# A change to a kernel

A Trainium2 kernel in raw Bass. Each change is traced through the code before it is run; then its result is given, and at the end why.

## The inputs

From the reference program:

~~~python
D_MODEL = 1024
BATCH = 1
SEQ = 512
DEPTH = 1
DEC_BATCH = 8
DEC_SEQ = 4
PAST_LEN = 1024
PAGE_SIZE = 128
D_A = D_MODEL // 2
G_A = 4
C_G = D_A // G_A
CHUNK = 128
HEAD_DIM = 64
H_G = 8
GROUPS = ((128, 1), (512, 4), (2048, 16))
N_GROUPS = 3
N_HEADS_B = H_G * N_GROUPS
D_QKV = N_HEADS_B * HEAD_DIM
D_B_OUT = H_G * HEAD_DIM
N_KEYS = 129
SUB_BLOCK = 128
ROT_DIM = HEAD_DIM // 4
ROPE_THETA = 500000.0
D_FF = 4 * D_MODEL
D_PLE = 256
D_IN = 2 * D_A + 3 * D_QKV + 2 * D_MODEL
EPS = 1e-6
NEG = -1e30
kernel_name = "gated_gmlp_dilated_attn_decoder_step"
_drawn_inputs = setup_inputs
def setup_inputs(seed: int = 0) -> dict:
    key = jax.random.key(seed)
    ks = jax.random.split(key, 32)
    f32 = jnp.float32
    def nrm(k, shape, scale=1.0):
        return jax.random.normal(k, shape, f32) * scale
    def gain(k, shape):
        return 1.0 + 0.05 * jax.random.normal(k, shape, f32)
    out = {
        "x_prompt": nrm(ks[0], (BATCH, SEQ, D_MODEL)),
        "x_sample": nrm(ks[1], (DEC_BATCH, DEC_SEQ, D_MODEL)),
        "p_prompt": nrm(ks[2], (DEPTH, BATCH, SEQ, D_PLE)),
        "p_sample": nrm(ks[3], (DEPTH, DEC_BATCH, DEC_SEQ, D_PLE)),
        "cache_kv_w128": nrm(ks[4], (DEPTH, DEC_BATCH, 2, min(GROUPS[0][0], PAST_LEN), H_G, HEAD_DIM)),
        "cache_kv_w512": nrm(ks[5], (DEPTH, DEC_BATCH, 2, min(GROUPS[1][0], PAST_LEN), H_G, HEAD_DIM)),
        "cache_kv_w2048": nrm(ks[6], (DEPTH, DEC_BATCH, 2, min(GROUPS[2][0], PAST_LEN), H_G, HEAD_DIM)),
        "g_mix": gain(ks[7], (DEPTH, D_MODEL)),
        "w_in": nrm(ks[8], (DEPTH, D_MODEL, D_IN), D_MODEL ** -0.5),
        "g_v": gain(ks[9], (DEPTH, D_A)),
        "w_s": nrm(ks[10], (DEPTH, G_A, CHUNK, CHUNK), CHUNK ** -0.5),
        "b_s": 1.0 + 0.1 * nrm(ks[11], (DEPTH, G_A, CHUNK)),
        "g_q": gain(ks[12], (DEPTH, HEAD_DIM)),
        "g_k": gain(ks[13], (DEPTH, HEAD_DIM)),
        "w_oa": nrm(ks[14], (DEPTH, D_A, D_MODEL), D_A ** -0.5),
        "w_ob": nrm(ks[15], (DEPTH, D_B_OUT, D_MODEL), D_B_OUT ** -0.5),
        "w_o": nrm(ks[16], (DEPTH, D_MODEL, D_MODEL), D_MODEL ** -0.5),
        "g_ffn": gain(ks[17], (DEPTH, D_MODEL)),
        "w_ff1": nrm(ks[18], (DEPTH, D_MODEL, D_FF), D_MODEL ** -0.5),
        "w_ff2": nrm(ks[19], (DEPTH, D_FF, D_MODEL), D_FF ** -0.5),
        "g_ple": gain(ks[20], (DEPTH, D_MODEL)),
        "w_ple_gate": nrm(ks[21], (DEPTH, D_MODEL, D_MODEL), D_MODEL ** -0.5),
        "w_ple_proj": nrm(ks[22], (DEPTH, D_PLE, D_MODEL), D_PLE ** -0.5),
    }
    return out
def setup_inputs(seed=0):
    import zlib
    import numpy as np
    out = dict(_drawn_inputs(seed))
    spreads = {}
    factors = {'g_q': 8.0, 'g_ple': 23.658}
    for name, (base, spread) in spreads.items():
        noise = np.random.default_rng([zlib.crc32(name.encode()), seed]).standard_normal(out[name].shape)
        drawn = base * np.exp(spread * noise) if base else spread * noise
        out[name] = __import__('jax').numpy.asarray(drawn.astype(out[name].dtype))
    for name, factor in factors.items():
        out[name] = (out[name] * factor).astype(out[name].dtype)
    return out
~~~

## The kernel

This version passes the check below. Parts that the changes do not touch are left out, as marked.

~~~python
import numpy as np
import concourse.bass as bass
from concourse import mybir
from contextlib import ExitStack
F32, F32R, BF16 = mybir.dt.float32, mybir.dt.float32r, mybir.dt.bfloat16
ALU, ACT, AX = mybir.AluOpType, mybir.ActivationFunctionType, mybir.AxisListType
D, SEQ, NB, T = 1024, 512, 8, 4
NS = NB * T
NT = SEQ + NS
HALF = NT // 2
H, HD, NG = 8, 64, 3
WIN = (128, 512, 1024)
# ... lines 13 to 18 left out
PANELS = []
for _g in range(NG):
    for _kind in ("q", "k", "v"):
        PANELS += [(_kind, _g, 0), (_kind, _g, 1)]
PANELS += [("va", 0, 0), ("va", 0, 1), ("u", 0, 0), ("u", 0, 1)]
PANELS += [("ga", 0, 0), ("ga", 0, 1), ("oa", 0, 0), ("ga", 0, 2), ("ga", 0, 3), ("oa", 0, 1)]
PANELS += [("gb", 0, i) for i in range(4)] + [("ob", 0, 0), ("ob", 0, 1)]
PANELS += [("wo", 0, i) for i in range(4)] + [("pj", 0, 0)]
P_FF = len(PANELS)
NATURAL = ("k", "q", "v", "va")
COLS = {"oa": 512, "ob": 512, "pj": 1024}
UNITS = []
for _p, (_kind, _g, _i) in enumerate(PANELS):
    _n = 3 if _kind in NATURAL else COLS.get(_kind, 256) // 128
    UNITS += [(_p, _kind, _g, _i, _s) for _s in range(_n)]
U_FF = len(UNITS)
NFF = 4
FF_PANELS, FF_UNITS = 8, 16
P_PG, U_PG = P_FF + NFF * FF_PANELS, U_FF + NFF * FF_UNITS
STAGED = [k not in ("v", "ga", "gb", "pj") for (_, k, _, _, _) in UNITS]
UNIT = {}
for _u, (_p, _kind, _g, _i, _s) in enumerate(UNITS):
    UNIT[_kind, _i * (COLS.get(_kind, 256) // 128) + _s if _kind not in NATURAL else (_g, _i, _s)] = _u
SQ_KINDS = ("k", "q", "va", "u")
def sq_count(u):
    return sum(1 for x in UNITS[:u + 1] if x[1] in SQ_KINDS)
GELU = [u for u in range(U_FF) if UNITS[u][1] in ("va", "u")]
def zc(u):
    return sum(STAGED[:u + 1]) + max(0, u + 1 - U_FF)
def panel_end(p):
    if p < P_FF:
        return max(u for u in range(U_FF) if UNITS[u][0] == p) + 1
    return U_FF + 2 * (p - P_FF + 1)
def kqn(u):
    return sum(1 for x in UNITS[:u] if x[1] in ("k", "q"))
# ... lines 54 to 59 stand in the diff
def paired(j):
    return PIECES[j][0] < 2
def score_bank(j):
    return j % 2 if paired(j) else 0
NEXT_IN_BANK = {j: next((x for x in range(j + 1, len(PIECES)) if score_bank(x) == score_bank(j)), None) for j in range(len(PIECES))}
MASKED_BY_ACT = [x for x in NEXT_IN_BANK.values() if x is not None]
KEYS = (32, 32, 16)
CHUNKS = []
for _g in range(NG):
    for _kind in ("keys", "values"):
        CHUNKS += [(_kind, _g, _j, 2) for _j in range(0, KEYS[_g], 2)] + [(_kind, _g, KEYS[_g], 1)]
NCH = len(CHUNKS)
RING = 5
CHUNKS_IN_SLOT = ("000000000002203112002102012102212213002103003002112111"
                  "103113122110000001131100121213200000000000")
CHUNKS_AT = {_s: int(_n) for _s, _n in enumerate(CHUNKS_IN_SLOT)}
CH_SLOT = [_s for _s in sorted(CHUNKS_AT) for _ in range(CHUNKS_AT[_s])]
assert len(CH_SLOT) == NCH, (len(CH_SLOT), NCH)
CH_AT = {}
for _n, _s in enumerate(CH_SLOT):
    CH_AT.setdefault(_s, []).append(_n)
CH_FIRST = {(k, g): [c[:2] for c in CHUNKS].index((k, g)) for k in ("keys", "values") for g in range(NG)}
CH_LAST = {(k, g): max(n for n, c in enumerate(CHUNKS) if c[:2] == (k, g)) for k in ("keys", "values") for g in range(NG)}
KEYS_END = [CH_SLOT[CH_LAST["keys", g]] for g in range(NG)]
VALUES_END = CH_SLOT[CH_LAST["values", NG - 1]]
def kind_count(n):
    return sum(1 for c in CHUNKS[:n + 1] if c[0] == CHUNKS[n][0])
# ... lines 87 to 143 left out
def small_steps(s):
    t, sc = TJOBS.get(s, []), [x for x in SJOBS.get(s, []) if not (paired(x[1]) and x[1] % 2)]
# ... lines 146 to 151 left out
def build(nc, t):
    ctx = ExitStack()
    with ctx:
        base = (nc.sbuf_base + 31) // 32 * 32
        A_H = 0
        A_W = A_H + 2 * KD * NT * 4
# ... lines 158 to 175 left out
        w_hi = sb("w_hi", [128, 2, 2048], F32R, A_W + 8192)
        w_lo = sb("w_lo", [128, 2, 2048], F32R, A_W + 8192 + 16384)
# ... lines 178 to 236 left out
        gk_b = sb("gk_b", [128, HD], F32, A_K + 3712)
        gcol = sb("gcol", [128, 3, KD], F32, A_K + 3968)
        mhalf = sb("mhalf", [128, 32], F32, A_K + 4064)
        st = sb("st", [128, 2, 32], F32, A_K + 4192)
        al = sb("al", [128, NG, 32], F32, A_K + 4448)
        mx = sb("mx", [128, 32], F32, A_K + 4832)
        rot = sb("rot", [128, 8, 16], F32, A_K + 4960)
        rot2 = sb("rot2", [128, 8, 16], F32, A_K + 5472)
        tril = sb("tril", [128, 128], F32, A_K + 5984)
        same_b = sb("same_b", [128, NS], F32, A_K + 6496)[NG * NS:128]
        kmask = sb("kmask", [128, 8], F32, A_K + 6624)
        fold = sb("fold", [128, 160], F32, A_K + 6656)
        mm = sb("mm", [8, NS], F32, A_K + 7296)
        fs = sb("fs", [128, 256], F32, A_K - 1024)[NS:2 * NS]
        mt, mx8 = Sn[0:H, 0:128], Sn[0:H, 128:256]
        assert base + ends[0] <= nc.sbuf_usable_end, (base + ends[0], nc.sbuf_usable_end)
        def pb(name, shape):
            return ctx.enter_context(nc.psum_tensor(name, shape, F32))
        gm = pb("gm", [128, 4, 512])
        psS = pb("psS", [128, 512])
        psT = pb("psT", [128, 2, 512])
        psO = pb("psO", [128, 512])
        def sem(name):
# ... lines 260 to 265 stand in the diff
        lo_rows = sem("lo_rows")
        fin_ready = sem("fin_ready")
        fin_stored = [sem("fin_stored0"), sem("fin_stored1"), sem("heads_stored")]
        gelu_arg, gelu_tanh = sem("gelu_arg"), sem("gelu_tanh")
        v_stored = [sem(f"v_stored{g}") for g in range(NG)]
        vn_stored, v_residues = [sem(f"vn_stored{g}") for g in range(NG)], sem("v_residues")
        t_ready, t_out, s_ready, max_ready = sem("t_ready"), sem("t_out"), sem("s_ready"), sem("max_ready")
        mask_written = sem("mask_written")
        exp_done, pv_ready, o_out = sem("exp_done"), sem("pv_ready"), sem("o_out")
        o_moved = sem("o_moved")
        chunk_landed = [sem(f"chunk_landed{r}") for r in range(RING)]
        late_landed = [sem(f"late_landed{r}") for r in range(RING)]
        q_landed, keys_used, values_used = sem("q_landed"), sem("keys_used"), sem("values_used")
        cache_copied = sem("cache_copied")
        MERGED = {UNIT["ob", m]: m for m in range(KD)}
        smp_masked, smp_exp, smp_den = sem("smp_masked"), sem("smp_exp"), sem("smp_den")
        top_row, top_all, top_exp, den_all, acc_ready = sem("top_row"), sem("top_all"), sem("top_exp"), sem("den_all"), sem("acc_ready")
        va_sq, va_rstd, va_done, va_stored = sem("va_sq"), sem("va_rstd"), sem("va_done"), sem("va_stored")
        mix_done, ab_hi, ab_lo = sem("mix_done"), sem("ab_hi"), sem("ab_lo")
        al_arg, al_exp, o1_scaled, b_ready = sem("al_arg"), sem("al_exp"), sem("o1_scaled"), sem("b_ready")
        ws_done, ws_rows = sem("ws_done"), sem("ws_rows")
        ident_in, gx_in, x_tile_in = sem("ident_in"), sem("gx_in"), [sem(f"x_tile_in{a}") for a in range(5)]
        const_in, const2_in, x_sq, x_rstd, x_scaled = sem("const_in"), sem("const2_in"), sem("x_sq"), sem("x_rstd"), sem("x_scaled")
        xt_ready = sem("xt_ready")
        h_hi_done, h_lo_done = sem("h_hi_done"), sem("h_lo_done")
        x2_in, p_in = sem("x2_in"), sem("p_in")
        xsq, ss_done, hid_hi, hid_lo = sem("xsq"), sem("ss_done"), sem("hid_hi"), sem("hid_lo")
        n_sum, n_ms, n_pow, n_diag, gate_tanh = (sem("n_sum"), sem("n_ms"), sem("n_pow"), sem("n_diag"), sem("gate_tanh"))
        zeroed, y_nat, y_stored = sem("zeroed"), sem("y_nat"), sem("y_stored")
        dve_step, pool_step, act_step = sem("dve_step"), sem("pool_step"), sem("act_step")
        def wview(p, hh, j=None):
            if j is not None:
                if p < 4:
                    w, r0, c0 = t["w_ff1"], 0, j * 1024 + p * 256
                    v = w.rearrange("(k p) n -> p k n", p=128)
                else:
                    v = t["w_ff2"].rearrange("(k p) n -> p k n", p=128)
                    r0, c0 = j * 8, (p - 4) * 256
                return v[:, bass.ds(r0 + 4 * hh, 4), bass.ds(c0, 256)]
            if p >= P_PG:
                kind, g, i = "pg", 0, p - P_PG
            else:
                kind, g, i = PANELS[p]
            name, c0 = {"k": ("w_in", 2 * DA + QKV + g * 512 + i * 256), "q": ("w_in", 2 * DA + g * 512 + i * 256),
                        "v": ("w_in", 2 * DA + 2 * QKV + g * 512 + i * 256), "va": ("w_in", DA + i * 256), "u": ("w_in", i * 256),
                        "ga": ("w_in", 2 * DA + 3 * QKV + i * 256), "gb": ("w_in", 2 * DA + 3 * QKV + D + i * 256),
                        "oa": ("w_oa", i * 512), "ob": ("w_ob", i * 512), "wo": ("w_o", i * 256),
                        "pj": ("w_ple_proj", 0), "pg": ("w_ple_gate", i * 256)}[kind]
            n = COLS.get(kind, 256)
            nk = 1024 // n
            return t[name].rearrange("(k p) n -> p k n", p=128)[:, hh * nk:(hh + 1) * nk, c0:c0 + n]
# ... lines 317 to 322 left out
        def chunk_loads(n):
            kind, g, j, nk = CHUNKS[n]
            x, r = (0 if kind == "keys" else 1), n % RING
            out = []
            if nk == 1:
# ... lines 328 to 340 left out
        def chunk_count(n):
            return sum(16 * len(chunk_loads(x)) for x in range(n % RING, n + 1, RING) if (CHUNKS[x][1] == 2) == (CHUNKS[n][1] == 2))
# ... lines 343 to 348 left out
            if UNITS[u][1] in ("k", "q") and stores_heads(u):
                FIN_STORES[kqn(u) % 3] += 16
        def fin_count(n):
            return sum(16 for u in range(U_FF) if UNITS[u][1] in ("k", "q") and stores_heads(u) and kqn(u) <= n and kqn(u) % 3 == n % 3)
        def wait_heads(engine, kind, g):
            for i in range(2):
                n = kqn(UNIT[kind, (g, i, 2)])
                engine.wait_ge(fin_stored[n % 3], fin_count(n))
        def s_bank(j):
            return gm[:, 3] if score_bank(j) else psS[:]
        def mask_of(j):
            g, _, pair = PIECES[j]
            return bc(masks[:, 2 + g], 1, 4) if g else bc(masks[:, 2:4], 1, 2) if pair else masks[:, 0:4]
        def x_bank(a, half):
            if a in (0, 3):
                return psT[:, half]
            if a == 1:
                return (psS, psO)[half][:]
            return gm[:, 2 + half]
        block = ctx.enter_context(nc.Block())
        @block.sync
        def _(sp):
# ... lines 371 to 378 stand in the diff
                kind, g, j, nk = CHUNKS[n]
                if n >= RING:
                    sp.wait_ge(keys_used if CHUNKS[n - RING][0] == "keys" else values_used, kind_count(n - RING))
                if nk == 1 and kind == "keys":
                    wait_heads(sp, "k", g)
                if nk == 1 and kind == "values":
                    sp.wait_ge(vn_stored[g], 16 * 2)
                for dst, src in chunk_loads(n):
                    sp.dma_start(dst, src).then_inc(chunk_landed[n % RING], 16)
            def load_queries(g):
                wait_heads(sp, "q", g)
                if g:
                    sp.wait_ge(keys_used, kind_count(CH_LAST["keys", g - 1]))
                src = q_rows[g].rearrange("(b t) f -> b t f", t=T)
                for tt in range(T):
                    sp.dma_start(Qb[tt:128:T], bc(src[:, tt], 1, 4)).then_inc(q_landed, 16)
            for a in range(2):
                sp.dma_start(xn[:, a], t["x_prompt"][128 * a:128 * a + 128]).then_inc(x_tile_in[a], 16)
            load_panel(0)
            for a in range(2, 4):
                sp.dma_start(xn[:, a], t["x_prompt"][128 * a:128 * a + 128]).then_inc(x_tile_in[a], 16)
            sp.dma_start(xs[:], t["x_sample"]).then_inc(x_tile_in[4], 16)
# ... lines 401 to 404 left out
            for s in range(SLOTS):
                p, kind, g, i, sub = UNITS[s]
                if sub == 0 and p + 1 < len(PANELS):
# ... lines 408 to 450 left out
            def hidden_group(j, final=False):
                for q in range(FF_PANELS):
                    load_panel(q, j, j * FF_PANELS + (P_FF + q))
            with sp.Fori(0, NFF - 1) as j:
                hidden_group(j)
            hidden_group(NFF - 1, final=True)
            for i in range(4):
                load_panel(P_PG + i, None, P_PG + i)
            sp.wait_ge(cache_copied, 16 * (64 + 32 + 16))
            for x in range(3):
                sp.wait_ge(fin_stored[x], FIN_STORES[x])
            for g in range(NG):
                sp.wait_ge(v_stored[g], V_STORES[g])
            for g in range(NG):
                sp.wait_ge(vn_stored[g], 16 * 2)
            sp.wait_ge(va_stored, 16 * 2)
            sp.wait_ge(y_stored, 16 * 4)
        @block.scalar
        def _(act):
            steps = [0]
            def link(ins):
                steps[0] += 1
                ins.then_inc(act_step, 1)
                act.wait_ge(act_step, steps[0])
            def split_hi(pp, r, free):
                for hh in range(2):
                    act.wait_ge(w_landed[hh], (pp + 1) * 16)
# ... lines 478 to 483 stand in the diff
                    act.wait_ge(z_used, n - 2)
                    prev = [x for x in range(u) if zc(x) == n - 2 and STAGED[x]][0]
                    if UNITS[prev][1] in ("k", "q"):
                        act.wait_ge(ssq_ready, kqn(prev) + 1)
                return (n - 1) % 2
            def evacuate(u):
                p, kind, g, i, sub = UNITS[u]
                act.wait_ge(unit_ready, u + 1)
                if kind in NATURAL:
                    rows = 128 if sub < 2 else NS
                    n = 512 if sub < 2 else 256
                    src = gm[0:rows, u % 3, 0:n]
                else:
                    src = gm[:, 2 * (u % 2):2 * (u % 2) + 2, 0:HALF]
                def two(ap):
                    return ap.rearrange("p (n c) -> p n c", n=2)
                if kind in ("k", "q", "va"):
                    r = stage_slot(u)
                    if sub == 2:
                        nc.scalar.copy(sq[0:NS, r, 256:512], gm[NS:2 * NS, u % 3, 0:256]).then_inc(lo_rows, 1)
                    else:
                        nc.scalar.activation(sq[:, r, 0:n], src, ACT.Square,
                                             scale=GELU_A ** 0.5 if kind == "va" else HD ** -0.5).then_inc(sq_ready, 1)
                        nc.scalar.copy(z[:, r, 0:n], src).then_inc(unit_out, 1)
                elif kind == "u":
# ... lines 509 to 511 left out
                elif kind == "v":
# ... lines 513 to 522 left out
                    cols = slice(256 * i, 256 * i + 256)
                    if sub < 2 and g > 0:
                        for x in range(2 * sub, 2 * sub + 2):
                            dst = t[f"kvp{g}"][1, 128 * x:128 * x + 128, cols].rearrange("p (h d) -> p h d", h=4)
                            act.dma_start(dst, V[g % 2][:, x, 4 * i:4 * i + 4, 0:HD]).then_inc(v_stored[g], 16)
                    elif sub == 1:
                        dst = t["kvp0"][1, :, cols].rearrange("i (h d) -> i h d", h=4)
                        act.dma_start(dst, V[0][:, 3, 4 * i:4 * i + 4, 0:HD]).then_inc(v_stored[g], 16)
                elif kind in ("ga", "gb"):
# ... lines 532 to 547 left out
                elif kind == "pj":
# ... lines 549 to 559 left out
            def gelu_tanh_of(u):
                _, kind, _, _, sub = UNITS[u]
                act.wait_ge(gelu_arg, GELU.index(u) + 1)
# ... lines 563 to 570 left out
            def merged_hi(m):
                act.wait_ge(z_used, zc(UNIT["ob", m]))
                nc.scalar.mul(h_hi[:, m], mA[:, m], 0.5).then_inc(h_hi_done, 1)
# ... lines 574 to 581 left out
            def take_transposes(job):
# ... lines 583 to 586 left out
                if kind == "qk":
# ... lines 588 to 598 left out
                    if qk == "k":
                        act.wait_ge(fin_ready, kqn(u) + 1)
                        f = fin[:, sub]
                        cols = slice(256 * i, 256 * i + 256)
                        done = fin_stored[sub]
                        if g == 0:
                            if sub == 1:
                                act.dma_start(t["kvp0"][0, :, cols], f[:, 256:512]).then_inc(done, 16)
                        else:
                            dst = t[f"kvp{g}"][0, :, cols].rearrange("(b p) f -> p b f", p=128)[:, 2 * sub:2 * sub + 2]
                            act.dma_start(dst, f.rearrange("p (a f) -> p a f", a=2)).then_inc(done, 16)
                elif kind == "pt":
# ... lines 611 to 615 left out
                elif kind == "ws":
                    nc.scalar.copy(wsT[:], src.rearrange("p (g n) -> p g n", g=4)).then_inc(t_out, 1)
                elif kind == "m1":
                    nc.scalar.copy(mt, src[0:H, 0:128]).then_inc(t_out, 1)
                elif kind == "m2":
                    nc.scalar.copy(sm[:, 5], src[:, 0:H]).then_inc(t_out, 1)
                elif kind == "ds":
                    nc.scalar.copy(sm[:, 6], src[:, 0:H]).then_inc(t_out, 1)
                elif kind == "sb":
# ... lines 625 to 627 left out
                elif kind == "mix":
# ... lines 629 to 633 left out
                elif kind == "mixs":
                    act.wait_ge(mix_done, 3)
                    nc.scalar.copy(sq[:, 0, 0:4 * NS], src[:, 0:4 * NS]).then_inc(t_out, 1)
                elif kind == "bt":
# ... lines 638 to 642 left out
                elif kind == "x":
                    k = job[1]
                    nc.scalar.copy(xT[:, k, 0:SEQ], src).then_inc(t_out, 1)
                elif kind == "xs":
                    nc.scalar.copy(xT[:, :, SEQ:NT], src[:, 0:KD * NS].rearrange("p (k n) -> p k n", k=KD)).then_inc(t_out, 1)
                elif kind == "p":
# ... lines 649 to 652 left out
                elif kind == "ps":
# ... lines 654 to 670 left out
            def store_sample_heads(u):
# ... lines 672 to 674 left out
                cols = slice(256 * i, 256 * i + 256)
                dst = t[f"kvs{g}"][:, 0, WIN[g] - T:WIN[g], cols] if qk == "k" else q_rows[g, :, cols]
# ... lines 677 to 705 left out
            for s in range(SLOTS):
# ... lines 707 to 724 left out
                for job in TJOBS.get(s, []):
                    take_transposes(job)
                if s - 1 in KEYS_END:
                    g_ = KEYS_END.index(s - 1)
# ... lines 729 to 735 left out
                for job in SJOBS.get(s, []):
# ... lines 737 to 755 left out
                if s == 62:
# ... lines 757 to 760 left out
                    for a in range(5):
                        src = va[:, a] if a < 4 else vas
                        rows = slice(0, 128) if a < 4 else slice(NG * NS, 128)
# ... lines 764 to 777 left out
            def take_y(m):
# ... lines 779 to 782 left out
                if m % 4 == 3:
                    cols = slice(128 * (m - 3), 128 * (m + 1))
                    act.wait_ge(y_nat, m + 1)
                    act.wait_ge(t_out, n + 1)
                    act.dma_start(t["y_prompt"].rearrange("(b p) d -> p b d", p=128)[:, :, cols], xn[:, :, cols]).then_inc(y_stored, 16)
                    act.dma_start(t["y_sample"][:, cols], xs[:, cols]).then_inc(y_stored, 16)
            def hidden_group(j, final=False):
                for q in range(FF_PANELS):
                    pp = j * FF_PANELS + (P_FF + q)
                    split_hi(pp + 1, (P_FF + q + 1) % 2, j * FF_UNITS + (U_FF + 2 * q))
                    for sub in range(2):
# ... lines 794 to 807 left out
                        elif final:
# ... lines 809 to 828 left out
        def _(pe):
            def small_step(s, n):
# ... lines 831 to 833 left out
                elif kind == "scores":
# ... lines 835 to 850 left out
            def natural_unit(u):
# ... lines 852 to 855 left out
                for x in range(2 if sub < 2 else 1):
                    if u < 2:
                        pe.wait_ge(h_lo_done, 4 * u + 2 * x + 2)
                    for k in range(KD):
                        if sub < 2:
                            tile = slice(128 * (2 * sub + x), 128 * (2 * sub + x) + 128)
                            lh, ll = h_hi[:, k, tile], h_lo[:, k, tile]
                            out = gm[:, u % 3, n * x:n * x + n]
                        wh, wl = w_hi[:, r, k * n:k * n + n], w_lo[:, r, k * n:k * n + n]
# ... lines 865 to 871 left out
                            both, out = hs[k // 4][:, k % 4], gm[0:2 * NS, u % 3, 0:n]
                            nc.tensor.matmul(out, both, wh, start=k == 0, stop=False)
                            last = nc.tensor.matmul(out, both, wl, start=False, stop=k == KD - 1)
                        if x * KD + k < (2 if sub < 2 else 1) * KD - 1:
                            between(u, x * KD + k, (2 if sub < 2 else 1) * KD)
                last.then_inc(unit_ready, 1)
                return last
            def block_unit(r, n, c0, nk, b2, rh, rl, k0=0, wait_k=None, u=0):
                for k in range(nk):
                    if wait_k is not None:
                        pe.wait_ge(*wait_k(k))
                    wh = w_hi[:, r, k * n + c0:k * n + c0 + 128]
                    wl = w_lo[:, r, k * n + c0:k * n + c0 + 128]
                    for w, x, first, end in ((wh, rh, k == 0, False), (wh, rl, False, False), (wl, rh, False, k == nk - 1)):
                        for half in range(2):
                            last = nc.tensor.matmul(gm[:, 2 * b2 + half, 0:HALF], w, x[:, k0 + k, half * HALF:(half + 1) * HALF],
                                                    start=first, stop=end)
                    if k < nk - 1:
                        between(u, k, nk)
                last.then_inc(unit_ready, 1)
                return last
            def unit(u):
# ... lines 894 to 900 stand in the diff
                    b2 = u % 2
                    pe.wait_ge(unit_out, u if UNITS[u - 1][1] in NATURAL else u - 1)
                    n = COLS.get(kind, 256)
                    r = p % 2
                    if kind in ("u", "ga", "gb"):
                        last = block_unit(r, n, 128 * sub, KD, b2, h_hi, h_lo, u=u)
                    elif kind in ("oa", "ob"):
                        k0 = 0 if kind == "oa" else 4
                        pe.wait_ge(ab_lo, 4 if kind == "oa" else 9)
                        last = block_unit(r, n, 128 * sub, 4, b2, x2_hi, x2_lo, k0, u=u)
                    elif kind == "wo":
                        wk = (lambda k: (h_lo_done, KD + 1 + k + 1)) if (i, sub) == (0, 0) else None
                        last = block_unit(r, n, 128 * sub, KD, b2, h_hi, h_lo, 0, wk, u)
                    elif kind == "pj":
                        pe.wait_ge(h_lo_done, HP + 3)
                        last = block_unit(r, n, 128 * sub, 2, b2, pT_hi, pT_lo)
            def t_bank(job):
                n = TINDEX[job]
                if n >= 2:
                    pe.wait_ge(t_out, n - 1)
                return psT[:, n % 2]
            def x_transposes(a):
                pe.wait_ge(x_scaled, a + 1)
# ... lines 924 to 936 left out
            def transposes(job):
# ... lines 938 to 946 left out
                elif kind == "xs":
                    for k in range(KD):
                        last = tr(out[:, NS * k:NS * k + NS], xs[:, 128 * k:128 * k + 128], ident[0:NS, 0:NS])
                elif kind == "p":
# ... lines 951 to 954 left out
                elif kind == "ps":
                    for k in range(2):
                        last = tr(out[:, NS * k:NS * k + NS], pns[:, 128 * k:128 * k + 128], ident[0:NS, 0:NS])
                elif kind == "qk":
# ... lines 959 to 966 left out
                elif kind == "pt":
# ... lines 968 to 973 left out
                elif kind == "ws":
# ... lines 975 to 977 left out
                elif kind == "m1":
                    pe.wait_ge(smp_masked, NG)
                    last = tr(out[0:H, 0:128], sm[:, 0], ident[:])
                elif kind == "m2":
                    pe.wait_ge(top_row, 1)
                    last = tr(out[:, 0:H], mx8, ident[0:H, 0:H])
                elif kind == "ds":
                    pe.wait_ge(den_all, 1)
                    last = nc.tensor.matmul(out[:, 0:H], fold[:, 0:128], sm[:, 2], start=True, stop=True)
                elif kind == "sb":
# ... lines 988 to 991 left out
                elif kind == "mix":
# ... lines 993 to 997 left out
                elif kind == "mixs":
# ... lines 999 to 1002 left out
                elif kind == "bt":
# ... lines 1004 to 1008 left out
            def scores(job):
# ... lines 1010 to 1015 left out
                for jj in both:
                    if jj in MASKED_BY_ACT:
                        pe.wait_ge(mask_written, MASKED_BY_ACT.index(jj) + 1)
                    else:
                        nc.tensor.matmul(s_bank(jj), identb[:], mask_of(jj), start=True, stop=False, skip_group_check=True)
                if g:
                    blocks = [(128 * a, slice(128 * a, 128 * a + 128), slice(128 * a, 128 * a + 128)) for a in range(4)]
                else:
                    blocks = []
                    for x in range(2):
                        for y in range(2):
                            b = 2 * pair + x
                            if b - 1 + y >= 0:
                                blocks.append((256 * x + 128 * y, slice(128 * b, 128 * b + 128), slice(128 * (b - 1 + y), 128 * (b + y))))
                for at, qs, ks in blocks:
                    for jj in both:
                        hd = PIECES[jj][1]
                        rows, c = slice(64 * (hd % 2), 64 * (hd % 2) + 64), hd // 2
# ... lines 1034 to 1074 left out
                    nc.tensor.transpose(psT[:, n % 2, 128 * a:128 * a + 128], xT[:, m, 128 * a:128 * a + 128], ident[:])
                if m >= 1:
                    pe.wait_ge(y_nat, m)
                nc.tensor.transpose(psO[0:NS, 0:128], xT[:, m, SEQ:NT], ident[:]).then_inc(t_ready, 1)
            def busy(n):
                for _ in range(n):
                    nc.tensor.matmul(gm[:, 3, 0:128], ones[:], ones[:], start=True, stop=True)
            pe.wait_ge(zeroed, 1)
            busy(22)
            pe.wait_ge(ident_in, 16)
            x_transposes(0)
            x_transposes(1)
            busy(8)
            for s in range(SLOTS):
                if s == UNIT["wo", 0]:
                    for n in range(len(STEPS[s - 1])):
                        small_step(s - 1, n)
                unit(s)
                if s == UNIT["pj", 3]:
                    norm_sum(0)
                if s == UNIT["pj", 7]:
                    norm_spread(0)
            def hidden_group(j, final=False):
# ... lines 1098 to 1104 stand in the diff
                        pe.wait_ge(unit_out, u - 1)
                        if q < 4:
                            wk = (lambda k: (h_lo_done, HP + 3 + k + 1)) if uu == 0 else None
                            last = block_unit((P_FF + q) % 2, 256, 128 * sub, KD, uu % 2, h_hi, h_lo, 0, wk)
                        else:
                            wk = (lambda k: (hid_lo, j * KD + (k + 1))) if uu == 8 else None
                            last = block_unit((P_FF + q) % 2, 256, 128 * sub, KD, uu % 2, x2_hi, x2_lo, 0, wk)
            with pe.Fori(0, NFF - 1) as j:
                hidden_group(j)
            hidden_group(NFF - 1, final=True)
# ... lines 1115 to 1121 stand in the diff
                    pe.wait_ge(unit_out, u - 1)
                    wk = (lambda k: (h_lo_done, HP + 3 + KD + k + 1)) if m == 0 else None
                    last = block_unit(pp % 2, 256, 128 * sub, KD, u % 2, h_hi, h_lo, 0, wk, u)
                    if m >= 2:
                        y_transposes(m - 2)
            y_transposes(KD - 2)
            y_transposes(KD - 1)
        @block.vector
        def _(dve):
            steps = [0]
            vec = nc.vector
            def link(ins):
                steps[0] += 1
                ins.then_inc(dve_step, 1)
                dve.wait_ge(dve_step, steps[0])
            def split_lo(pp, r):
                for hh in range(2):
                    dve.wait_ge(w_hi_done, pp * 2 + (hh + 1))
                    cols = slice(hh * 1024, hh * 1024 + 1024)
                    vec.tensor_tensor(w_lo[:, r, cols], w_raw[:, hh], w_hi[:, r, cols].bitcast(F32),
                                      ALU.subtract).then_inc(w_lo_done, 1)
            def shape_kq(u):
                sub = UNITS[u][4]
                return (128, 2) if sub < 2 else (NS, 1)
            def heads_rows(u):
                return slice(0, 128) if UNITS[u][4] < 2 else slice(NS, 2 * NS)
# ... lines 1148 to 1150 left out
            def sum_squares(u):
# ... lines 1152 to 1155 left out
                vec.tensor_reduce(st[at, 1, 16 + 8 * (n % 2):16 + 8 * (n % 2) + 4 * nt],
                                  sq[0:rows, r, 0:256 * nt].rearrange("p (h d) -> p h d", d=HD), AX.X, ALU.add).then_inc(ssq_ready, 1)
            def rotate_heads(u):
# ... lines 1159 to 1186 left out
                link(vec.tensor_tensor(fv[:, :, :, 0:16], a, b, ALU.add))
# ... lines 1188 to 1193 left out
            def join_samples(u):
                _, kind, g, i, sub = UNITS[u]
                r = (zc(u) - 1) % 2
                dve.wait_ge(lo_rows, sum(x[1] in NATURAL and x[4] == 2 for x in UNITS[:u + 1]))
# ... lines 1198 to 1201 left out
                vec.tensor_tensor(dst, gm[0:NS, u % 3, 0:256], lo, ALU.add).then_inc(unit_out, 1)
# ... lines 1203 to 1205 left out
            def gelu_inner(u):
# ... lines 1207 to 1210 left out
                vec.scalar_tensor_tensor(out=sq[0:rows, r, 0:n], in0=sq[0:rows, r, 0:n], scalar=1.0, in1=z[0:rows, r, 0:n],
                                         op0=ALU.add, op1=ALU.mult).then_inc(gelu_arg, 1)
            def gelu_outer(u):
# ... lines 1214 to 1216 left out
                dve.wait_ge(gelu_tanh, GELU.index(u) + 1)
                if GELU.index(u) == 0:
# ... lines 1219 to 1221 left out
                elif sub < 2:
# ... lines 1223 to 1226 left out
                vec.scalar_tensor_tensor(out=dst, in0=th, scalar=1.0, in1=zz, op0=ALU.add, op1=ALU.mult).then_inc(z_used, 1)
# ... lines 1228 to 1242 left out
            def take_keys(n):
                _, g, j, nk = CHUNKS[n]
                c = kv[:, n % RING, 0:nk]
                dve.wait_ge(landed(n), chunk_count(n))
                dve.wait_ge(q_landed, 16 * T * (g + 1))
                link(vec.tensor_tensor(c, c, bc(Qb[:], 1, nk), ALU.mult))
                vec.tensor_reduce(sc[:, j:j + nk], heads(c), AX.X, ALU.add).then_inc(keys_used, 1)
            def mask_weights(g):
# ... lines 1251 to 1253 left out
                if g == 0:
                    link(vec.tensor_tensor(sc[:, 0:T - 1], sc[:, 0:T - 1], bc(kmask[:, 0:T - 1], 2, H), ALU.add))
                link(vec.tensor_tensor(sc[:, n - 1], sc[:, n - 1], bc(kmask[:, 3 + (g > 0)], 1, H), ALU.add))
# ... lines 1257 to 1265 left out
            def sum_weights(g):
# ... lines 1267 to 1269 left out
                if g == 0:
                    link(vec.tensor_reduce(sm[:, 2], v, AX.X, ALU.add))
                else:
                    link(vec.tensor_reduce(sm[:, 3], v, AX.X, ALU.add))
                    link(vec.tensor_tensor(sm[:, 2], sm[:, 2], sm[:, 4], ALU.mult))
                    link(vec.tensor_tensor(sm[:, 2], sm[:, 2], sm[:, 3], ALU.add))
                    dve.wait_ge(values_used, kind_count(CH_LAST["values", g - 1]))
                    link(vec.tensor_tensor(heads(acc[:]), heads(acc[:]), bc(bc(sm[:, 4], 1, 2), 3, HD), ALU.mult))
            def take_values(n):
                _, g, j, nk = CHUNKS[n]
                c = kv[:, n % RING, 0:nk]
                first = n == CH_FIRST["values", 0]
                dve.wait_ge(landed(n), chunk_count(n))
                out = vec.tensor_tensor(heads(acc[:] if first else c), heads(c), bc(sc[:, j:j + nk], 3, HD), ALU.mult)
                if first:
                    out.then_inc(values_used, 1)
                else:
                    link(out)
                    dve.wait_ge(values_used, kind_count(n) - 1)
                    vec.tensor_tensor(acc[:, 0:nk], acc[:, 0:nk], c, ALU.add).then_inc(values_used, 1)
            def flat(O):
                return O[:].rearrange("p a h d -> p (a h) d")
            def add_to_x(m, zslot):
                vec.tensor_tensor(xT[:, m], xT[:, m], z[:, zslot], ALU.add).then_inc(z_used, 1)
            def norm_mean(n):
                dve.wait_ge(n_sum, 2 * n + 1)
                link(vec.tensor_scalar(st[:, 0, 16:20], psO[:, 0:4], 1.0 / D, EPS, ALU.mult, ALU.add))
                vec.tensor_scalar(st[0:NS, 0, 20:21], psO[0:NS, 4:5], 1.0 / D, EPS, ALU.mult, ALU.add).then_inc(n_ms, 1)
# ... lines 1298 to 1323 left out
            def tile_lo(a):
                for half in range(2):
                    dve.wait_ge(h_hi_done, 2 * a + half + 1)
                    at = (slice(None), slice(4 * half, 4 * half + 4), slice(128 * a, 128 * a + 128))
# ... lines 1328 to 1345 left out
            for s in range(SLOTS):
# ... lines 1347 to 1351 left out
                if sub == 0 and kind not in NATURAL:
# ... lines 1353 to 1375 left out
                if s == 65:
                    for gg in range(4):
                        dve.wait_ge(t_out, TINDEX[("mix", gg)] + 1)
                        v = sq[:, gg % 2, 0:SEQ].rearrange("p (c n) -> p c n", c=4)
                        link(vec.tensor_tensor(v, v, bc(bs_b[:, gg], 1, 4), ALU.add))
# ... lines 1381 to 1384 left out
                    link(vec.tensor_tensor(v, v, bc(bs_b[:, :, 0:T], 2, NB), ALU.add))
# ... lines 1386 to 1393 left out
                if s == 67:
# ... lines 1395 to 1400 left out
                    link(vec.tensor_tensor(o0, o0, o2, ALU.add))
                if s == 69:
                    dve.wait_ge(o1_scaled, 1)
                    link(vec.tensor_tensor(o0, o0, o1, ALU.add))
# ... lines 1405 to 1426 left out
                if s == VALUES_END + 1:
# ... lines 1428 to 1431 left out
                    link(vec.tensor_tensor(acc[:, 0], acc[:, 0], acc[:, 1], ALU.add))
# ... lines 1433 to 1438 left out
                if kind in NATURAL and sub == 2:
# ... lines 1440 to 1446 left out
                if kind == "oa":
# ... lines 1448 to 1452 left out
                    vec.scalar_tensor_tensor(out=mA[:, m], in0=tha[:, m % 4], scalar=1.0, in1=z[:, r], op0=ALU.add,
# ... lines 1454 to 1459 left out
                if kind == "ob":
                    m, r = 4 * i + sub, (zc(s) - 1) % 2
                    dve.wait_ge(unit_out, s + 1)
                    link(vec.scalar_tensor_tensor(out=z[:, r], in0=thb[:, m], scalar=1.0, in1=z[:, r], op0=ALU.add, op1=ALU.mult))
                    dve.wait_ge(z_used, zc(s) - 1)
                    vec.tensor_tensor(mA[:, m], mA[:, m], z[:, r], ALU.add).then_inc(z_used, 1)
                if kind == "wo":
                    m, r = 2 * i + sub, (zc(s) - 1) % 2
                    if m == 0:
                        dve.wait_ge(t_out, TINDEX[("xs",)] + 1)
                    dve.wait_ge(unit_out, s + 1)
                    add_to_x(m, r)
                if s in (97, 98):
                    k = s - 97
                    dve.wait_ge(t_out, TINDEX[("p", k)] + 1)
                    dve.wait_ge(h_hi_done, 3 * KD + k + 1)
                    vec.tensor_tensor(pT_lo[:, k, 0:SEQ], sqf[:, k, 0:SEQ], pT_hi[:, k, 0:SEQ].bitcast(F32), ALU.subtract).then_inc(h_lo_done, 1)
                if s == 99:
                    dve.wait_ge(t_out, TINDEX[("ps",)] + 1)
                    dve.wait_ge(h_hi_done, 3 * KD + 3)
                    vec.tensor_tensor(pT_lo[:, :, SEQ:NT], sqf[:, 0, 0:2 * NS].rearrange("p (k n) -> p k n", k=2),
                                      pT_hi[:, :, SEQ:NT].bitcast(F32), ALU.subtract).then_inc(h_lo_done, 1)
                if kind == "pj":
                    if sub == 5:
                        norm_mean(0)
                    if sub == 6:
                        norm_diagonals(0)
                    gained_lo(0, sub)
                for job in SJOBS.get(s, []):
# ... lines 1489 to 1495 stand in the diff
                        sum_weights(g_)
                first = CH_AT.get(s, [])[:1] if kind in ("k", "q") and sub == 1 else []
                for n in first:
                    (take_keys if CHUNKS[n][0] == "keys" else take_values)(n)
                if kind in ("k", "q") and sub < 2:
                    scale_heads(s)
                for n in CH_AT.get(s, [])[len(first):]:
                    (take_keys if CHUNKS[n][0] == "keys" else take_values)(n)
                if s in KEYS_END:
                    mask_weights(KEYS_END.index(s))
            norm_rows(0)
            def hidden_group(j, final=False):
                for q in range(FF_PANELS):
                    split_lo(j * FF_PANELS + (P_FF + q + 1), (P_FF + q + 1) % 2)
                    for sub in range(2):
                        uu = 2 * q + sub
                        u = j * FF_UNITS + (U_FF + uu)
                        r = (zc(U_FF) - 1 + uu) % 2
                        if q < 4:
                            dve.wait_ge(unit_out, u + 1)
                            if uu >= 2:
                                dve.wait_ge(hid_lo, j * KD + (uu - 1))
# ... lines 1518 to 1534 left out
            def finish_block(m):
# ... lines 1536 to 1538 left out
                link(vec.scalar_tensor_tensor(out=z[:, r], in0=z[:, r], scalar=1.0, in1=proj[:, m], op0=ALU.add, op1=ALU.mult))
                vec.scalar_tensor_tensor(out=xT[:, m], in0=z[:, r], scalar=0.5, in1=xT[:, m], op0=ALU.mult, op1=ALU.add).then_inc(z_used, 1)
# ... lines 1541 to 1551 left out
        def _(pool):
# ... lines 1553 to 1564 left out
            for a in range(5):
                pool.wait_ge(x_sq, a + 1)
                v = st[0:128 if a < 4 else NS, 0, a:a + 1]
                link(gp.tensor_scalar(v, v, 1.0 / D, EPS, ALU.mult, ALU.add))
# ... lines 1569 to 1571 left out
            def copy_window(x):
                n = (WIN[2] - T) * 512 // 4
                pair, part = (x // 4, x % 4) if isinstance(x, int) else x
# ... lines 1575 to 1577 left out
            def load_chunk(n):
                kind, g, j, nk = CHUNKS[n]
                pool.wait_ge(keys_used if CHUNKS[n - RING][0] == "keys" else values_used, kind_count(n - RING))
                if nk == 1 and kind == "keys":
                    wait_heads(pool, "k", g)
                if nk == 1 and kind == "values":
# ... lines 1584 to 1587 left out
                n = (WIN[g] - T) * 512 // parts
                src = t[f"cache{g}f"][bass.ds(pair, 1), T * 512 + part * n:T * 512 + (part + 1) * n].rearrange("o (x y) -> (o x) y", x=64)
                dst = t[f"kvs{g}f"][bass.ds(pair, 1), part * n:(part + 1) * n].rearrange("o (x y) -> (o x) y", x=64)
                pool.dma_start(dst, src).then_inc(cache_copied, 16)
            def add_square(m, n):
                pool.wait_ge(xsq, n + 1)
                if m == 0:
                    if n > 0:
                        pool.wait_ge(n_sum, 1)
                        pool.wait_ge(ss_done, n)
                    gp.tensor_copy(ss[:], sq[:, 0]).then_inc(ss_done, 1)
                else:
                    pool.wait_ge(ss_done, n)
                    gp.tensor_tensor(ss[:], ss[:], sq[:, m % 2], ALU.add).then_inc(ss_done, 1)
            def norm_inverse(n):
                pool.wait_ge(n_ms, n + 1)
                link(inverse_root(st[:, 0, 16:20]))
                inverse_root(st[0:NS, 0, 20:21]).then_inc(n_pow, 1)
            for s in range(SLOTS):
                p, kind, g, i, sub = UNITS[s]
                if s >= 1 and UNITS[s - 1][1] == "v" and UNITS[s - 1][4] == 2:
                    _, _, vg, vi, _ = UNITS[s - 1]
                    pool.wait_ge(unit_out, s)
# ... lines 1611 to 1616 stand in the diff
                    pool.wait_ge(ssq_ready, n + 1)
                    v = st[at, 1, 16 + 8 * (n % 2):16 + 8 * (n % 2) + 4 * nt]
                    if n:
                        pool.wait_ge(rstd_ready, n)
                    link(gp.tensor_scalar(v, v, EPS, None, ALU.add))
                    gp.tensor_tensor(v, v, mhalf[at, 0:4 * nt], ALU.pow).then_inc(rstd_ready, 1)
                for n in range(RING, NCH):
                    if s == CH_SLOT[n - RING] + 1 and CHUNKS[n][1] == 2:
                        load_chunk(n)
                if 38 <= s < 42:
                    a = s - 38
                    pool.wait_ge(o_out, 16)
                    for b in range(4):
                        pool.dma_start(O0[32 * b:32 * b + 32, a], O_blk[a:128:4, b]).then_inc(o_moved, 16)
                if s in COPY_AT:
                    pool.wait_ge(unit_ready, s)
                    copy_window(COPY_AT.index(s))
                if s == 52:
                    pool.wait_ge(const2_in, CONSTS2)
                    pool.wait_ge(fin_ready, 36)
                    gp.tensor_tensor(ws_tril[:], ws_nat[:], bc(tril[:], 1, 4), ALU.mult).then_inc(ws_done, 1)
                if s == 60:
# ... lines 1639 to 1642 left out
                if s == 62:
                    pool.wait_ge(va_sq, 5)
                    for v, half in ((st[:, 1, 0:4], mhalf[:, 0:4]), (st[NG * NS:128, 1, 4:5], mhalf[NG * NS:128, 0:1])):
                        link(gp.tensor_scalar(v, v, 0.25 / DA, EPS, ALU.mult, ALU.add))
# ... lines 1647 to 1678 left out
    before = np.where(k >= q, zero, no)
# ... lines 1680 to 1748 left out
~~~

## The check

Each version is built for the chip and then run in the instruction-level simulator with its race detector on. The run must end, and the outputs must be finite and agree with the reference within bounds. A version can fail by a data race, a semaphore race, a deadlock, NaN or inf, wrong values, a read of memory that it has not written, or a refusal by the build. The simulator fills memory that was never written with NaN and refuses most reads of bytes that still belong to an earlier tile. The race detector takes semaphore waits and drains, with what follows from them, as order. Queue order serves between TensorE's matmuls and transposes, except in the row-tile case below; on another engine it does not order a compute instruction's write after an earlier compute instruction's read, whatever the distance. It also counts as data races, when nothing orders them, two engines on one PSUM bank and 32-partition quadrant, reads included; two matmuls from different row tiles of one tiling mode into one bank and quadrant; and two Pool instructions in which different Q7 cores both read or both write the same 16 partitions, the cores being counted from each operand's start partition. A wait on an engine's compute instruction covers its earlier compute instructions. Most reads of SBUF or PSUM bytes last written under another tensor's name are refused, padding included.

## Change 1, to the kernel above

~~~diff
--- before.py
+++ after.py
@@ -54,6 +54,11 @@
 def stores_heads(u):
     _, kind, g, _, sub = UNITS[u]
     return sub == 2 or (kind == "k" and not (g == 0 and sub == 0))
+ADDED = [_p for _p in range(2, P_FF) if PANELS[_p - 1][0] in NATURAL]
+def split_count(pp):
+    if isinstance(pp, int) and pp < P_FF:
+        return 2 * sum(1 for x in range(pp + 1) if x not in ADDED)
+    return 2 * pp + (2 - 2 * len(ADDED))
 PIECES = [(0, 2 * c + x, b) for c in range(H // 2) for b in range(2) for x in range(2)] + [(1, h, 0) for h in range(H)] + [(2, h, 0) for h in range(H)]
 PIECE_SLOT = [18 + j for j in range(16)] + [36 + j for j in range(8)] + [54 + j for j in range(8)]
 S_AT = {s: j for j, s in enumerate(PIECE_SLOT)}
@@ -260,6 +265,7 @@
             return ctx.enter_context(nc.semaphore(name))
         w_landed = [sem("w_landed0"), sem("w_landed1")]
         w_hi_done, w_lo_done = sem("w_hi_done"), sem("w_lo_done")
+        w_negated, w_added = sem("w_negated"), sem("w_added")
         unit_ready, unit_out, z_used = sem("unit_ready"), sem("unit_out"), sem("z_used")
         gain_scaled = sem("gain_scaled")
         sq_ready, ssq_ready, rstd_ready = sem("sq_ready"), sem("ssq_ready"), sem("rstd_ready")
@@ -371,8 +377,10 @@
             def load_panel(p, j=None, pp=None):
                 pp = p if pp is None else pp
                 for hh in range(2):
-                    if not (isinstance(pp, int) and pp == 0):
-                        sp.wait_ge(w_lo_done, 2 * (pp - 1) + hh + 1)
+                    if isinstance(pp, int) and pp - 1 in ADDED:
+                        sp.wait_ge(w_hi_done, 2 * (pp - 1) + hh + 1)
+                    elif not (isinstance(pp, int) and pp == 0):
+                        sp.wait_ge(w_lo_done, split_count(pp - 1) + (hh - 1))
                     nk = 1024 // (256 if j is not None or p >= P_PG else COLS.get(PANELS[p][0], 256))
                     sp.dma_start(w_raw[:, hh].rearrange("p (k n) -> p k n", k=nk), wview(p, hh, j)).then_inc(w_landed[hh], 16)
             def load_chunk(n):
@@ -478,6 +486,11 @@
                     if hh == 0 and free is not None:
                         act.wait_ge(unit_ready, free)
                     nc.scalar.copy(w_hi[:, r, hh * 1024:(hh + 1) * 1024], w_raw[:, hh]).then_inc(w_hi_done, 1)
+                if isinstance(pp, int) and pp in ADDED:
+                    for hh in range(2):
+                        act.wait_ge(w_hi_done, 2 * pp + hh + 1)
+                        cols = slice(hh * 1024, hh * 1024 + 1024)
+                        nc.scalar.mul(w_lo[:, r, cols], w_hi[:, r, cols].bitcast(F32), -1.0).then_inc(w_negated, 1)
             def stage_slot(u):
                 n = zc(u)
                 if n > 2:
@@ -894,7 +907,10 @@
                 p, kind, g, i, sub = UNITS[u]
                 if sub == 0:
                     pe.wait_ge(w_hi_done, 2 * (p + 1))
-                    pe.wait_ge(w_lo_done, 2 * (p + 1))
+                    if p in ADDED:
+                        pe.wait_ge(w_added, 32 * (ADDED.index(p) + 1))
+                    else:
+                        pe.wait_ge(w_lo_done, split_count(p))
                 if kind in NATURAL:
                     last = natural_unit(u)
                 else:
@@ -1098,7 +1114,7 @@
                 for q in range(FF_PANELS):
                     pp = j * FF_PANELS + (len(PANELS) + q)
                     pe.wait_ge(w_hi_done, 2 * (pp + 1))
-                    pe.wait_ge(w_lo_done, 2 * (pp + 1))
+                    pe.wait_ge(w_lo_done, split_count(pp))
                     for sub in range(2):
                         uu = 2 * q + sub
                         u = j * FF_UNITS + (U_FF + uu)
@@ -1115,7 +1131,7 @@
             for i in range(4):
                 pp = P_PG + i
                 pe.wait_ge(w_hi_done, 2 * (pp + 1))
-                pe.wait_ge(w_lo_done, 2 * (pp + 1))
+                pe.wait_ge(w_lo_done, split_count(pp))
                 for sub in range(2):
                     u = U_PG + 2 * i + sub
                     m = 2 * i + sub
@@ -1489,7 +1505,7 @@
                     take_scores(job)
                 if tail:
                     scale_heads(s - 1)
-                if sub == 0 and kind in NATURAL:
+                if sub == 0 and kind in NATURAL and p + 1 not in ADDED:
                     split_lo(p + 1, (p + 1) % 2)
                 for g_ in range(NG):
                     if s == KEYS_END[g_] + 1:
@@ -1611,6 +1627,13 @@
                     cols = slice(256 * vi, 256 * vi + 256)
                     pool.dma_start(t[f"kvs{vg}"][:, 1, WIN[vg] - T:WIN[vg], cols],
                                    vn[NS * vg:NS * vg + NS, cols]).then_inc(vn_stored[vg], 16)
+                if sub == 0 and p + 1 in ADDED:
+                    x, r = ADDED.index(p + 1), (p + 1) % 2
+                    for hh in range(2):
+                        pool.wait_ge(w_negated, 2 * x + hh + 1)
+                        nk = 1024 // COLS.get(PANELS[p + 1][0], 256)
+                        pool.dma_start(w_lo[:, r, hh * 1024:(hh + 1) * 1024].rearrange("p (k n) -> p k n", k=nk),
+                                       wview(p + 1, hh).bitcast(F32R), accum_op=ALU.add).then_inc(w_added, 16)
                 if kind in ("k", "q"):
                     at, nt = (slice(0, 128), 2) if sub < 2 else (slice(NS, 2 * NS), 1)
                     n = kqn(s)
~~~

### Trace

1. Hunks in order.
   - `ADDED` and `split_count` are new index helpers.
   - Two new semaphores, `w_negated` and `w_added`.
   - `load_panel` changes its wait before refilling `w_raw`.
   - `split_hi` on ScalarE gains a write of `w_lo[:, r, cols]` as minus `w_hi`.
   - `unit` on TensorE waits on `w_added` for added panels, else on `split_count(p)`.
   - The two later TensorE waits use `split_count(pp)`.
   - VectorE skips `split_lo` for added panels.
   - Pool issues two accumulating DMAs per added panel into `w_lo`, incrementing `w_added`.

2. Numbers. Three groups of q, k, v with two panels each give panels 0 to 17. `va` is 18 and 19, `u` is 20 and 21. The six-entry `ga/oa` list ends at 27, the `gb/ob` list at 33, and `wo` and `pj` at 38, so `P_FF` = 39. `ADDED` holds p with panel p-1 natural, from 2: that is 2 to 20, 19 panels.

3. Does `split_count` match what VectorE still increments? `split_count(0)` = 2, `split_count(1)` = 4, and it stays 4 through 20. `split_count(21)` = 6 and `split_count(38)` = 78 - 38 = 40. The other branch at 39 gives 78 + 2 - 38 = 42, which continues it. The symbolic case j = 0, q = 0 waits in `load_panel` on `split_count(38) + (hh - 1)`, or 39 and 40. The counts agree.

4. Is `w_raw` refilled too early? For pp = 1 the wait is `w_lo_done` 1, 2. For pp = 2 it is 3, 4. For pp = 3 it is `w_hi_done` 5, 6. For pp = 21 it is `w_hi_done` 41, 42. In an added panel the only on-chip reader of `w_raw` is the `w_hi` copy, since `split_lo` is skipped and Pool reads DRAM through `wview`. This closes.

5. Does the negation overwrite `w_lo` while TensorE reads the panel two back? `split_hi` has `act.wait_ge(unit_ready, free)` ahead of both copies and both muls. The printed FF call passes the unit count before panel pp, which is the end of panel pp-1 when splitting pp+1. `unit_ready` rises on the last matmul of a unit, so earlier reads of `w_lo` are covered. The mul reads `w_hi` after `act.wait_ge(w_hi_done, 2 * pp + hh + 1)`, which orders the read after the write on ScalarE. Panel 1 is excluded from `ADDED`. For VectorE, `split_lo(21)` waits for `w_hi_done` of 21, behind the same `free`.

6. Operands. The accumulate is issued from Pool; the Trainium skill's DMA page makes accumulation and casting SWDGE only, and reads a float32r source as float32, with a float32r destination casting. So w is not truncated before the add, and w - w_hi is the intended residue. Panels 2 to 20 are all 256 wide, so `nk` = 4 and the view is [128, 4, 256], partitions in dim 0. Bytes 0 to 1023 or 1024 to 2047 (in elements) are each named once. Each DMA waits for its own `w_negated`, 2x + hh + 1, so the accumulate's seed has been written. This is legal as far as the page states.

7. Can Pool block the rest? At the first slot of panel p, Pool waits for the negation of p+1, which needs the landing of p+1, which needs `w_hi_done` of p. None of those printed waits needs Pool's later `rstd_ready` of that slot. The slot loop on ScalarE (707 to 724) is left out. No cycle shows.

8. `w_added` is one semaphore over all 19 panels. Can an increment of panel p+1 meet TensorE's wait for panel p? TensorE waits 32 * (index + 1) at the first unit of p. For p = 2 that is 32. Panel 2's DMAs are issued by Pool in the first slot of panel 1 (s = 3), and panel 3's in the first slot of panel 2 (s = 6). Before panel 3's issue Pool waits only on `w_negated` 3 and 4, and at slot 5 on `ssq_ready`, which concerns panel 1. It never waits on `w_added`.

9. What stands behind `w_negated` 3? ScalarE's split of panel 3 needs `w_landed` for 3; that load waits `w_hi_done` 5 and 6 only, the copies of panel 2, which precede panel 2's own DMAs. The `free` wait by the FF pattern is the end of panel 1, unit 6. TensorE's wait for panel 2 comes after unit 6 is finished. So panel 3's DMAs may start while panel 2's are incomplete, as far as these edges go.

10. Does another edge close it? It would if ScalarE evacuated unit 6 before splitting panel 3, since `unit_ready` 7 follows TensorE's `w_added` wait. That call site is in the omitted lines. The printed FF group splits pp+1 ahead of its sub loop. The printed FF group therefore points to the split coming first.

11. Consequence. With four DMAs on one semaphore and no other edge, 32 could be reached by early engine completions of panel 3 while panel 2 is short. The skill's DMA page warns of exactly this: a DMA posts 16 separate increments, and two DMAs in flight on one semaphore let a wait pass early; queue placement does not order completions. The kernel elsewhere separates such streams: `fin_stored[n % 3]`, `chunk_landed[n % RING]`, `x_tile_in[a]`. Here there is one name and no wait for the previous round. The wait has the same form for p = 10 (index 8, wait 288) and for p = 19 (576). Panel 20 (608) has no successor.

12. Weighing. Counts, `w_raw` reuse, `w_lo` reuse and the accumulate's operands hold. The weak place is `pe.wait_ge(w_added, 32 * (ADDED.index(p) + 1))` against the next panel's `then_inc(w_added, 16)`, unordered on the printed edges. In practice the earlier DMA has a panel's time to finish, so values would mostly be right, but the detector goes by order. The forecast is a semaphore race, with a pass possible if the omitted ScalarE slot code evacuates first.

Verdict before the run: it fails with a semaphore race (chance of passing: 40 in 100).

### Result

The version failed with a semaphore race.

~~~text
SemaphoreRace: Pool (I-12112) increments semaphore 105:w_added from 128 to 144 and is not ordered after PE (I-3368)'s wait for it >= 128, which can be met by Pool (I-12104) (incremented it to 112), Pool (I-12106) (incremented it to 128) and also by Pool (I-12106) (incremented it to 128) and this update: on hardware the wait may pass after either.
~~~

## Trying a fix

Steps 8 to 11 found this race. TensorE's wait at 128 is panel 5's, `ADDED` index 3. I-12104 and I-12106 are that panel's two DMAs; I-12112, 128 to 144, is panel 6's first. Alternating two semaphores separates neighbours, while `w_lo` reuse orders panels two apart.

~~~diff
--- before.py
+++ after.py
@@ -266,5 +266,5 @@
         w_landed = [sem("w_landed0"), sem("w_landed1")]
         w_hi_done, w_lo_done = sem("w_hi_done"), sem("w_lo_done")
-        w_negated, w_added = sem("w_negated"), sem("w_added")
+        w_negated, w_added = sem("w_negated"), [sem("w_added0"), sem("w_added1")]
         unit_ready, unit_out, z_used = sem("unit_ready"), sem("unit_out"), sem("z_used")
         gain_scaled = sem("gain_scaled")
@@ -909,5 +909,5 @@
                     pe.wait_ge(w_hi_done, 2 * (p + 1))
                     if p in ADDED:
-                        pe.wait_ge(w_added, 32 * (ADDED.index(p) + 1))
+                        pe.wait_ge(w_added[p % 2], 32 * (ADDED.index(p) // 2 + 1))
                     else:
                         pe.wait_ge(w_lo_done, split_count(p))
@@ -1634,5 +1634,5 @@
                         nk = 1024 // COLS.get(PANELS[p + 1][0], 256)
                         pool.dma_start(w_lo[:, r, hh * 1024:(hh + 1) * 1024].rearrange("p (k n) -> p k n", k=nk),
-                                       wview(p + 1, hh).bitcast(F32R), accum_op=ALU.add).then_inc(w_added, 16)
+                                       wview(p + 1, hh).bitcast(F32R), accum_op=ALU.add).then_inc(w_added[r], 16)
                 if kind in ("k", "q"):
                     at, nt = (slice(0, 128), 2) if sub < 2 else (slice(NS, 2 * NS), 1)
~~~

Panel p+2's increments follow its `w_negated`, which follows the `free` wait, likely the end of panel p, and so TensorE's wait for p. Panels 2 and 3 wait for 32, 4 and 5 for 64, panel 20 for 320, matching two DMAs each. One more semaphore is within the 256 on the core, of which some are reserved. The remaining risk is a second fault, such as a deadlock or an unordered access in left-out slot code, that the first report hid. Chance of passing: 82 in 100.

The patched version passed the check.

The pass confirms that two alternating semaphores close the reported race and that it hid no second fault that the check can see; the patched version was not run on a chip. It cures the fault: neighbouring panels' DMAs may still overlap, nothing of the change is given up, and the cost is one more semaphore. That `free` is the end of panel p rests on a left-out call, as the forecast says.

## Why change 1 failed

For a wait for at least a count, an increment that the wait did not count is safe if it is ordered after the wait or after the increments that the wait counted, and panel 6's was neither; the message shows the first half, and the DMA page's separate engine completions explain the second. Before the change VectorE's `split_lo` raised `w_lo_done`, one engine's instructions in turn. On a chip TensorE could read a `w_lo` that still partly holds minus `w_hi`, so a chip may be harmed (not run).

The trace in hindsight. The trace's forecast was right and for the right cause; steps 8 to 11 decided it, with the warning on two DMAs sharing a semaphore. The reported pair, panels 5 and 6, is not one that step 11 lists; why panels 2 and 3 were not the pair reported is not shown.

Step 8's "waits only" is too narrow: Pool also waits on `ssq_ready` at slots 3 and 4 and on `rstd_ready`, among others; it does not wait on `w_added`, as step 8 says. Step 9 misnumbers the unit in "the end of panel 1, unit 6" and "after unit 6 is finished": panel 1 ends with unit 5 (a `unit_ready` count of 6), and unit 6 is panel 2's first. Step 7's "needs `w_hi_done` of p" holds only through VectorE's `split_lo` for p = 1, where `load_panel(2)` waits `w_lo_done` 3 and 4, as step 4 has it.

Step 10 inferred the split's place from a left-out call; the result settles only that no edge orders the reported pair. Step 7's search for a cycle also rested on left-out ScalarE lines; the patched version's pass shows that there was no deadlock.

To carry over. When DMAs for successive buffers count on one semaphore and the consumer waits for each buffer in turn, check that the next buffer's DMA is issued only after the consumer's wait for the previous one, or after the previous DMAs have completed; guarding reuse of the buffer two rounds later does not order the neighbouring rounds.
